# A change to a kernel

A Trainium2 kernel in raw Bass. Each change is traced through the code before it is run; then its result is given, and at the end why.

## The inputs

From the reference program:

~~~python
D_MODEL = 1024
BATCH = 1
SEQ = 512
DEPTH = 2
DEC_BATCH = 8
DEC_SEQ = 4
PAST_LEN = 4096
PAGE_SIZE = 128
N_A_LAYERS = DEPTH // 2
N_B_LAYERS = DEPTH - N_A_LAYERS
CONV_WIDTH = 31
D_FF = 4 * D_MODEL
N_HEADS = 8
QK_NOPE_DIM = 128
QK_ROPE_DIM = 64
V_HEAD_DIM = 128
Q_LORA = 768
KV_LORA = 256
ROPE_BASE = 10000.0
Q_BLOCK = 128
RMS_EPS = 1e-6
LN_EPS = 1e-5
ATTN_SCALE = (QK_NOPE_DIM + QK_ROPE_DIM) ** -0.5
kernel_name = 'yoco_conformer_conv_mla_decoder_step'
_drawn_inputs = setup_inputs
def setup_inputs(seed: int = 0) -> dict:
    key = jax.random.key(seed)
    ks = iter(jax.random.split(key, 40))
    f32 = jnp.float32
    n_pages = PAST_LEN // PAGE_SIZE
    n_used = DEC_BATCH * n_pages
    n_phys = (n_used * 5) // 4
    def nrm(shape, scale):
        return jax.random.normal(next(ks), shape, f32) * scale
    def gain(shape):
        return 1.0 + nrm(shape, 0.05)
    na, nbl = N_A_LAYERS, N_B_LAYERS
    d = D_MODEL
    page_table = jax.random.permutation(next(ks), n_phys)[:n_used].reshape(DEC_BATCH, n_pages).astype(jnp.int32)
    return {
        'x_prompt': nrm((BATCH, SEQ, d), 1.0),
        'x_sample': nrm((DEC_BATCH, DEC_SEQ, d), 1.0),
        'state_conv': nrm((na, DEC_BATCH, CONV_WIDTH - 1, d), 0.5),
        'cache_ckv': nrm((n_phys, PAGE_SIZE, KV_LORA), 1.0),
        'cache_kpe': nrm((n_phys, PAGE_SIZE, QK_ROPE_DIM), 1.0),
        'page_table': page_table,
        'g_mix': gain((DEPTH, d)),
        'g_ffn': gain((DEPTH, d)),
        'w_up': nrm((DEPTH, d, D_FF), d ** -0.5),
        'w_down': nrm((DEPTH, D_FF, d), 0.5 * D_FF ** -0.5),
        'w_pw1': nrm((na, d, 2 * d), d ** -0.5),
        'b_pw1': nrm((na, 2 * d), 0.02),
        'w_dw': nrm((na, CONV_WIDTH, d), CONV_WIDTH ** -0.5),
        'b_dw': nrm((na, d), 0.02),
        'g_cln': gain((na, d)),
        'b_cln': nrm((na, d), 0.02),
        'w_pw2': nrm((na, d, d), d ** -0.5),
        'b_pw2': nrm((na, d), 0.02),
        'g_kv_in': gain((d,)),
        'w_dkv': nrm((d, KV_LORA), d ** -0.5),
        'g_ckv': gain((KV_LORA,)),
        'w_kr': nrm((d, QK_ROPE_DIM), d ** -0.5),
        'w_uk': nrm((KV_LORA, N_HEADS, QK_NOPE_DIM), KV_LORA ** -0.5),
        'w_uv': nrm((KV_LORA, N_HEADS, V_HEAD_DIM), KV_LORA ** -0.5),
        'w_dq': nrm((nbl, d, Q_LORA), d ** -0.5),
        'g_q': gain((nbl, Q_LORA)),
        'w_uq': nrm((nbl, Q_LORA, N_HEADS * QK_NOPE_DIM), Q_LORA ** -0.5),
        'w_qr': nrm((nbl, Q_LORA, N_HEADS * QK_ROPE_DIM), Q_LORA ** -0.5),
        'w_o': nrm((nbl, N_HEADS * V_HEAD_DIM, d), (N_HEADS * V_HEAD_DIM) ** -0.5),
        'g_final': gain((d,)),
    }
def setup_inputs(seed=0):
    import zlib
    import numpy as np
    out = dict(_drawn_inputs(seed))
    spreads = {}
    factors = {'cache_ckv': 2.77,
     'cache_kpe': 5.254,
     'b_pw1': 2.716,
     'b_cln': 4.382,
     'b_pw2': 2.711,
     'g_q': 8.0}
    for name, (base, spread) in spreads.items():
        noise = np.random.default_rng([zlib.crc32(name.encode()), seed]).standard_normal(out[name].shape)
        drawn = base * np.exp(spread * noise) if base else spread * noise
        out[name] = __import__('jax').numpy.asarray(drawn.astype(out[name].dtype))
    for name, factor in factors.items():
        out[name] = (out[name] * factor).astype(out[name].dtype)
    return out
~~~

## The kernel

This version passes the check below. Parts that the changes do not touch are left out, as marked.

~~~python
from contextlib import ExitStack
import concourse.bass as bass
import numpy as np
from concourse import mybir
F32 = mybir.dt.float32
F32R = mybir.dt.float32r
I32 = mybir.dt.int32
ALU = mybir.AluOpType
ACT = mybir.ActivationFunctionType
AX = mybir.AxisListType
P = 128
D = 1024
DC = D // P
NP = 512
NB, NT = 8, 4
NS = NB * NT
T = NP + NS
HALF = T // 2
# ... lines 19 to 29 left out
NH = 8
ROPE = 64
QL, KL = 768, 256
QC, KC = QL // P, KL // P
# ... lines 34 to 37 left out
CPS = PAST // CK
NCH = NB * CPS
CB = 6
SETS = 4
SK = CK // 2
NSC = NCH // 2
SPB = CPS // 2
# ... lines 45 to 50 left out
VEC, at = {}, 0
# ... lines 52 to 57 left out
CON, at = {}, 0
# ... lines 59 to 62 left out
class Seq:
    def __init__(self, eng, sem, lag=0, n=0):
        self.eng, self.sem, self.n, self.lag, self.term = eng, sem, n - lag, 0, None
    def __call__(self, k=1):
        self.n += k
        if self.term is not None:
            self.eng.wait_ge(self.sem, self.term + self.n)
        elif self.n > 0:
            self.eng.wait_ge(self.sem, self.n)
# ... lines 72 to 76 left out
class Unit:
    def __init__(self, kind, n, nk, block=None, col=0, c=0, m=P):
        self.kind, self.n, self.nk, self.block, self.col, self.c, self.m = kind, n, nk, block, col, c, m
def plan():
    units, blocks = [], []
    def block(name, n, k, cols, dmas=1):
        blocks.append(dict(name=name, n=n, k=k, cols=cols, dmas=dmas, last=None))
# ... lines 84 to 92 left out
    for c in range(DC):
        b = block("pw1", c, DC, 2 * P, 2)
        units.extend([Unit("a", c, DC, b, 0), Unit("g", c, DC, b, P)])
# ... lines 96 to 98 left out
    units.append(Unit("kr", 0, DC, block("kr", 0, DC, P, 2), 0))
    pairs("dq", QC)
    uq = [None]
    def queries(h):
        if h % 2 == 0:
# ... lines 104 to 118 stand in the diff
        if x.block is not None:
            blocks[x.block]["last"] = u
    need = [0, 0]
    for n, b in enumerate(blocks):
        need[n % 2] += 16 * b["dmas"]
        b["landed"] = need[n % 2]
    return units, blocks
def decoder_program(nc, xT, hist, vecs, cons, rope_tab, rows0, page_table, cache_ckv, cache_kpe, w_pw1, w_pw2, w_up, w_down,
                    w_dkv, w_kr, w_dq, w_uq, w_qr, w_uk, w_ukT, w_uv, w_o,
                    o_y, o_convp, o_convs, o_ckv, o_kpe):
    units, blocks = plan()
    NU = len(units)
    at_u = {}
    for u, un in enumerate(units):
        at_u.setdefault((un.kind, un.n, un.c), u)
    U_PW2, U_KV, U_KR, U_DQ = at_u["pw2", 0, 0], at_u["dkv", 0, 0], at_u["kr", 0, 0], at_u["dq", 0, 0]
    U_WO = at_u["wo", 0, 0]
# ... lines 136 to 139 left out
    with ExitStack() as ctx:
        def sb(name, shape, dt=F32, to=ctx):
            return to.enter_context(nc.sbuf_tensor(name, shape, dt))
        def sem(name):
            return ctx.enter_context(nc.semaphore(name))
        x = sb("x", [P, DC, T])
        mh, ml = sb("mh", [P, DC, T], F32R), sb("ml", [P, DC, T], F32R)
        raw = sb("raw", [P, 2, DC * 2 * P])
        wh, wl = sb("wh", [P, 2, D], F32R), sb("wl", [P, 2, D], F32R)
        t0, t1 = sb("t0", [P, T]), sb("t1", [P, T])
        sq = sb("sq", [P, 2, T])
        acc = sb("acc", [P, T])
        rstd = sb("rstd", [P, T])
        vec, con = sb("vec", [P, NVEC]), sb("con", [P, NCON])
        qs = sb("qs", [P, KC + 2, NB, NS])
# ... lines 155 to 160 left out
        ps = ctx.enter_context(nc.psum_tensor("ps", [P, 8, 512], F32))
        first_half = ExitStack()
        xh, xl = sb("xh", [P, DC, T], F32R, first_half), sb("xl", [P, DC, T], F32R, first_half)
# ... lines 164 to 169 left out
        mean, acc2 = sb("mean", [P, T], F32, conv_mem), sb("acc2", [P, T], F32, conv_mem)
        invd = sb("invd", [P, P], F32, conv_mem)
        sm, var, rs = sb("sm", [P, 5, 2], F32, conv_mem), sb("var", [P, 5], F32, conv_mem), sb("rs", [P, 5], F32, conv_mem)
        tap = sb("tap", [P, NB, NT, TAPS], F32, conv_mem)
        conv_mem.close()
        att_mem = ExitStack()
        wukT, wuk = sb("wukT", [P, NH, KL], F32, att_mem), sb("wuk", [P, KC, NH, P], F32, att_mem)
# ... lines 177 to 183 stand in the diff
        kv_mem = ExitStack()
        kv, rk = sb("kv", [P, 3, T], F32, kv_mem), sb("rk", [P, T], F32, kv_mem)
        kv_mem.close()
        pth, ptl = sb("pth", [P, 10 * P], F32R, att_mem), sb("ptl", [P, 10 * P], F32R, att_mem)
        att_mem.close()
# ... lines 189 to 207 left out
        kt = sb("kt", [P, 10, SK], F32, smp_mem)
# ... lines 209 to 216 left out
        s_vec, s_con, s_hist, s_idx, s_att = (sem(n) for n in ("s_vec", "s_con", "s_hist", "s_idx", "s_att"))
        s_x = [sem(f"s_x{i}") for i in range(4)]
        w_in = [sem("w_in0"), sem("w_in1")]
        w_hi, w_lo = sem("w_hi"), sem("w_lo")
        mm, freed = sem("mm"), sem("freed")
        src, hi, lo = sem("src"), sem("hi"), sem("lo")
        sq_src, sq_out, sq_used = sem("sq_src"), sem("sq_out"), sem("sq_used")
        sum_mm, root, recip = sem("sum_mm"), sem("root"), sem("recip")
        setup = sem("setup")
        dve_at, act_at, pool_at = sem("dve_at"), sem("act_at"), sem("pool_at")
        gate_in, gate = sem("gate_in"), sem("gate")
        u_out = sem("u_out")
        diag_out, conv_mm, conv_used = sem("diag_out"), sem("conv_mm"), sem("conv_used")
        part_act, part_dve, fold_mm = sem("part_act"), sem("part_dve"), sem("fold_mm")
        half_sum, half_mm, mean_out = sem("half_sum"), sem("half_mm"), sem("mean_out")
        stat_in, mean_mm, small_mm, var_out, rs_out, rs_mm = (
            sem(n) for n in ("stat_in", "mean_mm", "small_mm", "var_out", "rs_out", "rs_mm"))
        y_in = sem("y_in")
        rot = sem("rot")
        kcopy = sem("kcopy")
        vn_mm, k_hi, v_hi = sem("vn_mm"), sem("k_hi"), sem("v_hi")
        sc_mm, sc_max, pr_exp, pr_out = sem("sc_mm"), sem("sc_max"), sem("pr_exp"), sem("pr_out")
        pt_mm, pt_hi, pt_lo = sem("pt_mm"), sem("pt_hi"), sem("pt_lo")
        pv_mm, pv_hi, pv_lo = sem("pv_mm"), sem("pv_hi"), sem("pv_lo")
        qn_out, qa_mm = sem("qn_out"), sem("qa_mm")
        c_in = [sem(f"c_in{i}") for i in range(CB)]
        kt_mm, kt_act, kt_dve = sem("kt_mm"), sem("kt_act"), sem("kt_dve")
        ks_mm, ks_max, ks_exp = sem("ks_mm"), sem("ks_max"), sem("ks_exp")
        kp_mm, kp_out = sem("kp_mm"), sem("kp_out")
        ko_mm, ko_out = sem("ko_mm"), sem("ko_out")
        n_mm, n_max, n_exp, n_pt, n_out = (sem(n) for n in ("n_mm", "n_max", "n_exp", "n_pt", "n_out"))
        zeros = sem("zeros")
        e_in, e_diff, e_exp, e_wn, e_fold, e_mm, e_out = (
            sem(n) for n in ("e_in", "e_diff", "e_exp", "e_wn", "e_fold", "e_mm", "e_out"))
        s_mm, s_hi, s_lo = sem("s_mm"), sem("s_hi"), sem("s_lo")
        y_out, y_out2, s_out = sem("y_out"), sem("y_out2"), sem("s_out")
        ident = con[:, CON["ident"]:CON["ident"] + P]
        ones = con[:, CON["ones"]:CON["ones"] + P]
        cos, sin = rope[:, 0, :], rope[:, 1, :]
# ... lines 256 to 266 left out
        def halves(ap):
            return ap.rearrange("p (a b) -> p a b", a=2)
        def acc_of(u):
            return ps[:, 2 * (u % 2):2 * (u % 2) + 2, 0:HALF]
        def f32(ap):
            return ap.bitcast(F32)
# ... lines 273 to 278 left out
        def keys_at(n):
            return ps[:, RING[n % 4], :]
# ... lines 281 to 288 left out
        qns = acc[:, 0:NH * NS].rearrange("p (h s) -> p h s", s=NS)
        def weight(w, u):
            un = units[u]
            return w[:, u % 2, 0:un.nk * un.m].rearrange("p (c m) -> p c m", c=un.nk)
        def weight_raw(u):
            un = units[u]
            if un.kind == "uk":
                return wuk[:, :, un.n, :]
            if un.kind == "uv":
                return wuv[:, :, 2 * un.n:2 * un.n + 2, :].rearrange("p c h m -> p c (h m)")
            b = blocks[un.block]
            place = raw[:, un.block % 2, 0:b["k"] * b["cols"]].rearrange("p (c m) -> p c m", c=b["k"])
            return place[:, :, un.col:un.col + P]
        NORMS = [DC, DC, DC, DC, KC, QC, DC, DC]
# ... lines 303 to 309 stand in the diff
            def place_of(n):
                b = blocks[n]
                return raw[:, n % 2, 0:b["k"] * b["cols"]].rearrange("p (c m) -> p c m", c=b["k"])
# ... lines 313 to 380 left out
        def _(pool):
# ... lines 382 to 426 left out
            def gather(j):
                if j >= CB:
                    pool.wait_ge(ko_mm, 1 + (j - CB) // 2 + 1)
                at = rows[:, j // CPS, j % CPS:j % CPS + 1]
# ... lines 431 to 460 left out
            for c in range(DC - YP, DC):
                pf.tensor_tensor(yo[:, c, :], yo[:, c, :], rstd[:, :], ALU.mult).then_inc(y_out2, 1)
        @block.scalar
        def _(act):
            af = nc.scalar
# ... lines 466 to 468 left out
            def load_roots():
                af.activation(eps[:, 2:3], eps[:, 0:1], ACT.Sqrt).then_inc(act_at, 1)
                own()
            def high(u, landed=None, over=None):
# ... lines 473 to 477 left out
                if u >= 2:
                    act.wait_ge(mm, u - 1 if over is None else over)
                af.activation(weight(wh, u), weight_raw(u), ACT.Copy).then_inc(w_hi, 1)
            def ahead(u):
                if u + 2 < NU:
                    high(u + 2)
            def split_hi(dst, a, scale=1.0):
                af.activation(dst, a, ACT.Copy, scale=scale).then_inc(hi, 1)
            nsq = [0]
            def square(a):
                lo_sq()
                af.activation(sq[:, nsq[0] % 2, :], a, ACT.Square).then_inc(sq_out, 1)
                nsq[0] += 1
            def root_of(dim, e=0, to=None):
# ... lines 492 to 500 stand in the diff
                    square(v[:, k, :])
            def partial(c):
                act.wait_ge(conv_mm, c + 1)
                if c > 0:
                    act.wait_ge(fold_mm, c)
                for i in range(2):
                    af.activation(vst[:, i, :], ps[:, conv_bank(c) + i, :], ACT.Copy).then_inc(part_act, 1)
# ... lines 508 to 521 left out
            for c in range(DC):
# ... lines 523 to 526 left out
                af.activation(t1[:, :], t1[:, :], ACT.Sigmoid, bias=V("b_pw1", DC + c)).then_inc(gate, 1)
# ... lines 528 to 544 left out
            def new_x(u, dst, g):
                ahead(u)
                c = units[u].n
                act.wait_ge(freed, u + 1)
# ... lines 549 to 571 left out
            act.wait_ge(mm, U_KV)
            for c in range(KC):
                ahead(U_KV + c)
                for k in range(c * DC // KC, (c + 1) * DC // KC):
                    split_hi(mh[:, k, :], x[:, k, :], V("g_mix1", k))
            for c in range(KC):
                act.wait_ge(freed, U_KV + c + 1)
                square(kv[:, c, :])
            def low_rank(c):
                ahead(U_DQ + c)
                act.wait_ge(freed, U_DQ + c + 1)
                split_hi(xh[:, c, :], t0[:, :], V("g_q", c))
# ... lines 584 to 590 stand in the diff
            src_(3)
            for c in range(KC):
                split_hi(kh[:, c, :], kv[:, c, 0:NP])
            for part in (slice(0, 64), slice(64, P)):
                at = slice(0, 2) if part.start == 0 else slice(2, 4)
                split_hi(kr[part, at, :], kv[part, KC, 0:NP].unsqueeze(1).to_broadcast([64, 2, NP]))
            af.activation(k_new[:, :, :], kv[:, :, NP:T], ACT.Copy).then_inc(kcopy, 1)
            for c in range(2, QC):
# ... lines 599 to 609 stand in the diff
                for e in range(2):
                    for half in range(2):
                        af.activation(
                            qs[64 * half:64 * half + 64, KC + half, :, NT * (2 * n + e):NT * (2 * n + e + 1)],
# ... lines 614 to 633 stand in the diff
                    p = pr[:, POFF[i]:POFF[i] + P * (i + 1)]
# ... lines 635 to 641 stand in the diff
            rotary(0)
            rotary_samples(0)
            project(0)
            for h in range(NH):
                softmax()
                if h + 1 < NH:
                    if (h + 1) % 2 == 0:
                        rotary((h + 1) // 2)
# ... lines 650 to 676 stand in the diff
            def folded_out(b):
# ... lines 678 to 684 stand in the diff
                              accum_out=stn[:, n, 1:2]).then_inc(n_exp, 1)
            keys(0, (4, 6))
            act.wait_ge(n_pt, 1)
            af.activation(pn[:, :, :].rearrange("p a b -> p (a b)"), ps[0:NS, 5, 0:2 * P], ACT.Copy).then_inc(n_out, 1)
            keys(0, (8,))
            for i in range(NSC):
# ... lines 691 to 698 left out
                af.activation(pts[:, :, :].rearrange("p a b -> p (a b)"), ps[:, 5, :], ACT.Copy).then_inc(kp_out, 1)
# ... lines 700 to 705 left out
            af.activation(mh[:, :, NP:T], ps[:, 5, 0:NH * NS].rearrange("p (h s) -> p h s", s=NS), ACT.Copy).then_inc(s_hi, 1)
# ... lines 707 to 710 left out
            for c in range(DC):
                u = LASTF[1] + DC + c
                ahead(u)
                act.wait_ge(freed, u + 1)
                square(x[:, c, :])
                af.activation(yo[:, c, :], x[:, c, :], ACT.Copy, scale=V("g_final", c)).then_inc(y_in, 1)
            root_of(D)
        @block.vector
        def _(dve):
# ... lines 720 to 722 left out
            def link(ins):
                ins.then_inc(dve_at, 1)
                own()
# ... lines 726 to 748 left out
            def scaled(u, dst):
                dve.wait_ge(mm, u + 1)
                df.tensor_tensor(halves(dst), acc_of(u), halves(rstd[:, :]), ALU.mult).then_inc(freed, 1)
                dve.wait_ge(freed, u + 1)
# ... lines 753 to 923 left out
            nrot = [0]
            def turn(dst):
                nrot[0] += 4
                dve.wait_ge(s_att, 64)
                dve.wait_ge(rot, nrot[0])
                df.tensor_tensor(t1[:, :], t1[:, :], sin, ALU.mult).then_inc(dve_at, 1)
                df.tensor_tensor(t0[:, :], t0[:, :], cos, ALU.mult).then_inc(dve_at, 1)
                own(2)
                df.tensor_tensor(dst, t0[:, :], t1[:, :], ALU.add).then_inc(src, 1)
# ... lines 933 to 940 left out
            dve.wait_ge(src, FB * DC + 1)
            low_rank(0)
            reciprocal(rk[:, :])
            for c in range(KC):
                df.scalar_tensor_tensor(kv[:, c, :], kv[:, c, :], V("g_ckv", c), rk[:, :], ALU.mult, ALU.mult).then_inc(src, 1)
# ... lines 946 to 948 left out
            for c in range(KC):
                low(kl[:, c, :], kv[:, c, 0:NP], kh[:, c, :])
            hi_(2)
            nlo[0] += 2
            df.tensor_tensor(kr[0:64, 2, :], kv[0:64, KC, 0:NP], f32(kr[0:64, 0, :]), ALU.subtract).then_inc(lo, 1)
            df.tensor_tensor(kr[64:P, 1, :], kv[64:P, KC, 0:NP], f32(kr[64:P, 2, :]), ALU.subtract).then_inc(lo, 1)
            for c in range(2, QC):
                low_rank(c)
                add_square(False)
# ... lines 958 to 965 stand in the diff
                df.tensor_tensor(xl[0:64, QC, 0:NP], t0[64:P, 0:NP], f32(xl[64:P, QC, 0:NP]), ALU.subtract).then_inc(lo, 1)
            def project(h):
                if h > 0:
                    low_done()
                    dve.wait_ge(qn_out, h)
                scaled(PROJ[h], tq)
                low(xl[:, QC + 1, :], tq, xh[:, QC + 1, :])
                df.tensor_copy(qns[:, h, :], tq[:, NP:T]).then_inc(qn_out, 1)
            khi_, vhi_ = Seq(dve, k_hi), Seq(dve, v_hi)
# ... lines 975 to 988 stand in the diff
                for i in (3, 2, 1, 0):
                    sc_()
                    df.tensor_tensor_reduce(out=prob(i), in0=ps[:, SBANK[i], 0:P * (i + 1)], in1=mask_prompt(i), scale=-SCALE, scalar=BIG,
                                            op0=ALU.add, op1=ALU.min, accum_out=stat[:, 0, i:i + 1]).then_inc(sc_max, 1)
            def normed():
                exp_(4)
                link(df.reciprocal(stat[:, 2, :], stat[:, 1, :]))
# ... lines 996 to 1003 stand in the diff
                softmax()
                normed()
                if h + 1 < NH:
# ... lines 1007 to 1009 left out
                for g in range(3):
                    pth_()
                    df.tensor_tensor(ptl[:, TGROUPS[g]], ps[:, 4 + g, 0:TGROUPS[g].stop - TGROUPS[g].start], f32(pth[:, TGROUPS[g]]),
# ... lines 1013 to 1028 stand in the diff
                dve.wait_ge(zeros, 5)
                at, g = SPB * (b % 2), NS * (b % SETS)
                for s in range(SETS):
                    df.tensor_copy(e_g[:, s, :, :], st[NS * s:NS * (s + 1), at:at + SPB, :]).then_inc(e_in, 1)
                df.tensor_copy(e_g[:, SETS, 0, :], stn[g:g + NS, b // SETS, :]).then_inc(e_in, 1)
            def folds(b):
# ... lines 1035 to 1037 left out
                for s in range(SETS):
                    df.tensor_tensor(fold_w[NS * s:NS * (s + 1), b % 2, :, :], ident32.unsqueeze(1).to_broadcast([NS, SPB, NS]),
                                     wn[:, s, :].unsqueeze(2).to_broadcast([NS, SPB, NS]), ALU.mult).then_inc(e_fold, 1)
                g = b % SETS
                df.tensor_scalar(fold_new[NS * g:NS * (g + 1), g, :], ident32, wn[:, SETS, 0:1], None, ALU.mult).then_inc(e_fold, 1)
            def weights(b):
                dve.wait_ge(e_in, (SETS + 1) * (b + 1))
                link(df.tensor_reduce(e_m[:, 0:1], e_g[:, :, :, 0], AX.XY, ALU.max))
                df.tensor_scalar(e_d[:, :, :], e_g[:, :, :, 0], e_m[:, 0:1], None, ALU.subtract).then_inc(e_diff, 1)
                dve.wait_ge(e_exp, b + 1)
                link(df.tensor_tensor(e_t[:, :, :], e_w[:, :, :], e_g[:, :, :, 1], ALU.mult))
                link(df.tensor_reduce(e_m[:, 1:2], e_t[:, :, :], AX.XY, ALU.add))
                link(df.reciprocal(e_m[:, 2:3], e_m[:, 1:2]))
                if b > 0:
                    dve.wait_ge(e_fold, (SETS + 1) * b)
                df.tensor_scalar(wn[:, :, :], e_w[:, :, :], e_m[:, 2:3], None, ALU.mult).then_inc(e_wn, 1)
            def values_out(i):
                dve.wait_ge(ko_mm, i + 2)
# ... lines 1056 to 1067 stand in the diff
                    df.tensor_copy(onew[:, :, :].rearrange("p a b -> p (a b)"), ps[:, 6, :]).then_inc(ko_out, 1)
                else:
                    values_out(i - 1)
                if i >= SPB and i % SPB == 0:
# ... lines 1072 to 1074 left out
                m = st[:, i % SETS, 0:1]
                link(df.tensor_reduce(m, ps[:, 3 + i % 2, :], AX.X, ALU.max))
                df.tensor_scalar(nmx[:, i % SETS:i % SETS + 1], m, -SCALE, None, ALU.mult).then_inc(ks_max, 1)
# ... lines 1078 to 1086 stand in the diff
                new_x(U_WO + c, xl2, xh2, "g_ffn1")
            reciprocal()
            mlp(1)
            for c in range(DC):
                u = LASTF[1] + DC + c
                dve.wait_ge(mm, u + 1)
                df.tensor_tensor(halves(x[:, c, :]), acc_of(u), halves(x[:, c, :]), ALU.add).then_inc(freed, 1)
# ... lines 1094 to 1097 left out
            for c in range(DC - YP):
                df.tensor_tensor(yo[:, c, :], yo[:, c, :], rstd[:, :], ALU.mult).then_inc(y_out, 1)
        @block.tensor
        def _(pe):
            tf = nc.tensor
            lo_, root_ = Seq(pe, lo), Seq(pe, root, 1)
            nsum = [0]
            def begin(u, split=None, free=None):
                pe.wait_ge(w_lo, u + 1 if split is None else split)
                if u >= 2:
                    pe.wait_ge(freed, u - 1 if free is None else free)
            def product(u, ah, al, fresh=False, split=None, free=None, cols=None):
                begin(u, split, free)
                hw, lw = weight(wh, u), weight(wl, u)
                nk = units[u].nk
                cols = cols or [(h, slice(h * HALF, (h + 1) * HALF), HALF) for h in range(2)]
                for k in range(nk):
                    if fresh:
                        lo_()
                    for n, (w, a) in enumerate(((hw, ah), (hw, al), (lw, ah))):
                        for bank, part, width in cols:
                            m = tf.matmul(ps[:, 2 * (u % 2) + bank, 0:width], w[:, k, :], a[:, k, part],
                                          start=(k == 0 and n == 0), stop=(k == nk - 1 and n == 2))
                m.then_inc(mm, 1)
            def sums():
                nsum[0] += 1
                pe.wait_ge(sq_used, sum(NORMS[:nsum[0]]))
                root_()
                for h in range(2):
                    m = tf.matmul(ps[:, 6 + h, 0:HALF], ones, acc[:, h * HALF:(h + 1) * HALF], start=True, stop=True)
                m.then_inc(sum_mm, 1)
# ... lines 1129 to 1208 left out
            for j in range(5):
                at = slice(0, P) if j < 4 else slice(P - NS, P)
# ... lines 1211 to 1234 left out
            sums()
            product(U_KV + 1, xh, xl)
            product(U_KR, xh, xl)
            lo_(DC)
            product(U_DQ, mh, ml)
            sums()
            for c in range(1, QC):
                product(U_DQ + c, mh, ml)
# ... lines 1243 to 1254 stand in the diff
                m.then_inc(mm, 1)
            def scores(h):
                lo_(3 if h % 2 == 0 else 1)
                pe.wait_ge(freed, UK[h] + 1)
                e = h % 2
                for i in (3, 2, 1, 0):
                    if i == 0 and h > 0:
                        pe.wait_ge(pv_lo, h)
                    q, n = slice(i * P, (i + 1) * P), P * (i + 1)
                    out = ps[:, SBANK[i], 0:n]
                    tf.matmul(out, xh[:, QC + 1, q], knh[:, 0:n], start=True, stop=False)
                    tf.matmul(out, xh[:, QC + 1, q], knl[:, 0:n], start=False, stop=False)
                    tf.matmul(out, xl[:, QC + 1, q], knh[:, 0:n], start=False, stop=False)
                    qr = (xh, xl)[e][:, QC, q]
                    tf.matmul(out, qr, kr[:, 3 * e, 0:n], start=False, stop=False)
                    tf.matmul(out, qr, kr[:, 2 - e, 0:n], start=False, stop=True).then_inc(sc_mm, 1)
            def turned(h):
                pe.wait_ge(pr_out, 4 * h + 4)
                for j in range(4):
                    for i in range(j, 4):
                        at = (3 * P if j == 3 else 0) + (i - j) * P
                        at = at - P if j == 3 else at
                        m = tf.transpose(ps[:, 4 + min(j, 2), at:at + P],
                                         pr[:, POFF[i] + j * P:POFF[i] + (j + 1) * P], ident)
# ... lines 1279 to 1325 stand in the diff
                for g in groups:
                    j, k = 2 * i + g // 5, g % 5
                    if k == 0:
                        pe.wait_ge(c_in[j % CB], 32 * (j // CB + 1))
                    n = 10 * i + g
                    if n >= 4:
                        pe.wait_ge((kt_act, kt_dve)[n % 2], (n - 4) // 2 + 1)
                    for q in range(4):
                        a = (rotaries(j)[:, 2 * q * ROPE:2 * (q + 1) * ROPE] if k == 4 else
# ... lines 1335 to 1340 stand in the diff
                pe.wait_ge(kt_dve, 5 * (i + 1))
                for c in range(3):
                    for s in range(SETS):
                        q = qs[:, c if c < KC else KC + s % 2, b, :]
                        k = kt[:, 5 * (s // 2) + (2 * (s % 2) + c if c < KC else 4), :]
                        m = tf.matmul(ps[NS * s:NS * (s + 1), 3 + i % 2, :], q, k, start=(c == 0), stop=(c == 2))
# ... lines 1347 to 1374 left out
            def probs_turned(i):
# ... lines 1376 to 1378 left out
                for q in range(SETS):
                    m = tf.transpose(ps[:, 5, q * P:(q + 1) * P], ss[:, q * P:(q + 1) * P], ident)
                m.then_inc(kp_mm, 1)
            def values(i):
                pe.wait_ge(kp_out, i + 1)
                pe.wait_ge(ko_out, i + 1)
                for q in range(SETS):
                    for s in range(SETS):
                        r = 2 * q + s % 2
# ... lines 1388 to 1397 stand in the diff
            for i in range(NSC):
                if i >= SPB and i % SPB == 1:
# ... lines 1400 to 1419 stand in the diff
def kernel(x_prompt, x_sample, state_conv, cache_ckv, cache_kpe, page_table, g_mix, g_ffn, w_up, w_down,
           w_pw1, b_pw1, w_dw, b_dw, g_cln, b_cln, w_pw2, b_pw2, g_kv_in, w_dkv, g_ckv, w_kr, w_uk, w_uv,
           w_dq, g_q, w_uq, w_qr, w_o, g_final):
# ... lines 1423 to 1425 left out
    features = lambda a: n(a).reshape(-1, P).T
# ... lines 1427 to 1442 left out
    ins = dict(
# ... lines 1444 to 1452 left out
    ins = {k: np.ascontiguousarray(a) for k, a in ins.items()}
# ... lines 1454 to 1465 left out
~~~

## The check

Each version is built for the chip and then run in the instruction-level simulator with its race detector on. The run must end, and the outputs must be finite and agree with the reference within bounds. A version can fail by a data race, a semaphore race, a deadlock, NaN or inf, wrong values, a read of memory that it has not written, or a refusal by the build. The simulator fills memory that was never written with NaN and refuses most reads of bytes that still belong to an earlier tile.

## Change 1, to the kernel above

~~~diff
--- before.py
+++ after.py
@@ -104,15 +104,14 @@
             units.append(Unit("qr", h // 2, QC, block("qr", h // 2, QC, P), 0))
             uq[0] = block("uq", h, QC, 2 * P)
         units.append(Unit("uq", h, QC, uq[0], (h % 2) * P))
-    def keys_values(h):
-        units.append(Unit("uk", h, KC))
-        if h % 2 == 0:
-            units.append(Unit("uv", h // 2, KC, m=2 * P))
-    keys_values(0)
+    units.append(Unit("uk", 0, KC))
+    units.extend([Unit("uv", 0, KC, c=a, m=2 * P) for a in range(2)])
     queries(0)
     for h in range(1, NH):
         queries(h)
-        keys_values(h)
+        units.append(Unit("uk", h, KC))
+        if (h + 1) // 2 < NH // 2:
+            units.append(Unit("uv", (h + 1) // 2, KC, c=(h + 1) % 2, m=2 * P))
     pairs("wo", DC)
     mlp(1)
     for u, x in enumerate(units):
@@ -177,7 +176,7 @@
         kh, kl = sb("kh", [P, KC, NP], F32R, att_mem), sb("kl", [P, KC, NP], F32R, att_mem)
         kr = sb("kr", [P, 4, NP], F32R, att_mem)
         knh, knl = sb("knh", [P, NP], F32R, att_mem), sb("knl", [P, NP], F32R, att_mem)
-        vh, vl = sb("vh", [P, 2, 4, 2 * P], F32R, att_mem), sb("vl", [P, 2, 4, 2 * P], F32R, att_mem)
+        vv = sb("vv", [P, 2, 2, 4, 2 * P], F32R, att_mem)
         pr = sb("pr", [P, 10 * P], F32, att_mem)
         rope = sb("rope", [P, 2, T], F32, att_mem)
         stat = sb("stat", [P, 3, 4], F32, att_mem)
@@ -303,7 +302,7 @@
         PROJ = [at_u["uq", h, 0] for h in range(NH)]
         QR = [at_u["qr", n, 0] for n in range(NH // 2)]
         UK = [at_u["uk", h, 0] for h in range(NH)]
-        UV = [at_u["uv", n, 0] for n in range(NH // 2)]
+        UV = [[at_u["uv", n, a] for a in range(2)] for n in range(NH // 2)]
         block = ctx.enter_context(nc.Block())
         @block.sync
         def _(sp):
@@ -492,9 +491,11 @@
                 root_in()
                 af.activation(halves(to or rstd[:, :]), SUMS, ACT.Sqrt, bias=eps[:, e:e + 1],
                               scale=1.0 / dim).then_inc(root, 1)
-            def rotate():
+            def rotate(u):
                 for k in range(4):
-                    af.activation(t1[32 * k:32 * k + 32, :], t0[32 * (k ^ 1):32 * (k ^ 1) + 32, :], ACT.Copy).then_inc(rot, 1)
+                    to, of = slice(32 * k, 32 * k + 32), slice(32 * (k ^ 1), 32 * (k ^ 1) + 32)
+                    a = t0[of, :] if u == U_KR else ps[of, 2 * (u % 2):2 * (u % 2) + 2, 0:HALF]
+                    af.activation(t1[to, :] if u == U_KR else halves(t1[to, :]), a, ACT.Copy).then_inc(rot, 1)
             def squares_after(c):
                 for k in STAT_AFTER.get(c, ()):
                     sq_in()
@@ -584,7 +585,7 @@
                 square(t0[:, :])
             ahead(U_KR)
             act.wait_ge(freed, U_KR + 1)
-            rotate()
+            rotate(U_KR)
             low_rank(0)
             root_of(KL, 0, rk[:, :])
             low_rank(1)
@@ -599,11 +600,12 @@
                 low_rank(c)
             def rotary(n):
                 ahead(QR[n])
-                act.wait_ge(freed, QR[n] + 1)
-                rotate()
+                act.wait_ge(mm, QR[n] + 1)
+                rotate(QR[n])
                 src_()
                 split_hi(xh[0:64, QC, 0:NP], t0[0:64, 0:NP])
                 split_hi(xl[64:P, QC, 0:NP], t0[64:P, 0:NP])
+                ahead(PROJ[2 * n])
             def rotary_samples(n):
                 if n == 0:
                     act.wait_ge(zeros, 2)
@@ -614,20 +616,32 @@
                             t0[64 * e:64 * e + 64, NP:T].rearrange("p (b t) -> p b t", t=NT),
                             ACT.Copy).then_inc(kcopy, 1)
             def project(h):
-                ahead(PROJ[h])
+                if h % 2 == 1:
+                    ahead(PROJ[h])
                 act.wait_ge(freed, PROJ[h] + 1)
                 split_hi(xh[:, QC + 1, :], tq)
             def keys_high(h):
                 ahead(UK[h])
                 act.wait_ge(mm, UK[h] + 1)
                 af.activation(knh[:, :], ps[:, 2 * (UK[h] % 2), :], ACT.Copy).then_inc(k_hi, 1)
-            def values_high(n):
-                ahead(UV[n])
-                act.wait_ge(mm, UV[n] + 1)
-                for g in range(2):
-                    af.activation(vh[:, n % 2, 2 * g:2 * g + 2, :].rearrange("p a b -> p (a b)"),
-                                  ps[:, 2 * (UV[n] % 2) + g, :], ACT.Copy).then_inc(v_hi, 1)
+            def values_high(n, a):
+                u = UV[n][a]
+                ahead(u)
+                act.wait_ge(mm, u + 1)
+                af.activation(vv[:, n % 2, 0, 2 * a:2 * a + 2, :].rearrange("p a b -> p (a b)"),
+                              ps[:, 2 * (u % 2), :], ACT.Copy).then_inc(v_hi, 1)
             max_, pt_, pv_ = Seq(act, sc_max), Seq(act, pt_mm), Seq(act, pv_mm)
+            def queries_s():
+                act.wait_ge(qa_mm, 1)
+                for c in range(KC):
+                    af.activation(qs[:, c, :, :].rearrange("p b (h t) -> p h b t", t=NT),
+                                  ps[:, 3, c * NH * NS:(c + 1) * NH * NS].rearrange("p (h b t) -> p h b t", h=NH, t=NT), ACT.Copy).then_inc(kcopy, 1)
+            def keys(i, groups):
+                if i >= NSC:
+                    return
+                for g in groups:
+                    act.wait_ge(kt_mm, 10 * i + g + 1)
+                    af.activation(kt[:, g, :], keys_at(10 * i + g), ACT.Copy).then_inc(kt_act, 1)
             def softmax():
                 for i in (3, 2, 1, 0):
                     max_()
@@ -635,7 +649,8 @@
                     af.activation(p, p, ACT.Exp, bias=stat[:, 0, i:i + 1], scale=-1.0,
                                   accum_out=stat[:, 1, i:i + 1]).then_inc(pr_exp, 1)
             keys_high(0)
-            values_high(0)
+            values_high(0, 0)
+            values_high(0, 1)
             act.wait_ge(vn_mm, 1)
             af.activation(v_new[:, :], ps[0:NS, 5, 0:KL], ACT.Copy).then_inc(kcopy, 1)
             root_of(QL)
@@ -650,27 +665,21 @@
                     project(h + 1)
                 if h == 0:
                     act.wait_ge(s_out, 64)
+                if h == NH - 1:
+                    queries_s()
                 for g in range(3):
                     pt_()
                     af.activation(pth[:, TGROUPS[g]], ps[:, 4 + g, 0:TGROUPS[g].stop - TGROUPS[g].start], ACT.Copy).then_inc(pt_hi, 1)
                 if h + 1 < NH:
                     keys_high(h + 1)
-                    if (h + 1) % 2 == 0:
-                        values_high((h + 1) // 2)
+                    if h // 2 + 1 < NH // 2:
+                        values_high(h // 2 + 1, h % 2)
+                else:
+                    keys(0, (0, 2))
                 pv_()
                 af.activation(mh[:, h, 0:NP], ps[:, 7, :], ACT.Copy).then_inc(pv_hi, 1)
                 if h + 1 < NH and (h + 1) % 2 == 0:
                     rotary_samples((h + 1) // 2)
-            act.wait_ge(qa_mm, 1)
-            for c in range(KC):
-                af.activation(qs[:, c, :, :].rearrange("p b (h t) -> p h b t", t=NT),
-                              ps[:, 4, c * NH * NS:(c + 1) * NH * NS].rearrange("p (h b t) -> p h b t", h=NH, t=NT), ACT.Copy).then_inc(kcopy, 1)
-            def keys(i, groups):
-                if i >= NSC:
-                    return
-                for g in groups:
-                    act.wait_ge(kt_mm, 10 * i + g + 1)
-                    af.activation(kt[:, g, :], keys_at(10 * i + g), ACT.Copy).then_inc(kt_act, 1)
             def weights_out(b):
                 act.wait_ge(e_diff, b + 1)
                 af.activation(e_w[:, :, :], e_d[:, :, :], ACT.Exp, scale=SCALE).then_inc(e_exp, 1)
@@ -678,7 +687,6 @@
                 act.wait_ge(e_mm, b + 1)
                 af.activation(os_[:, :, :, NT * b:NT * b + NT].rearrange("p c h t -> p (c h) t"),
                               folded_at(2 * b + 2).rearrange("p (a t) -> p a t", t=NT), ACT.Copy).then_inc(e_out, 1)
-            keys(0, (0, 2))
             act.wait_ge(n_max, 2)
             for n in range(2):
                 af.activation(sn[:, n, :], sn[:, n, :], ACT.Exp, bias=nmxn[:, n:n + 1], scale=SCALE,
@@ -958,8 +966,14 @@
             def rotary(n):
                 if n > 0:
                     dve.wait_ge(kcopy, 2 + 4 * n)
-                scaled(QR[n], t0[:, :])
-                turn(t0[:, :])
+                u = QR[n]
+                nrot[0] += 4
+                dve.wait_ge(mm, u + 1)
+                link(df.tensor_tensor(halves(t0[:, :]), acc_of(u), halves(cos), ALU.mult))
+                dve.wait_ge(rot, nrot[0])
+                df.tensor_tensor(t1[:, :], t1[:, :], sin, ALU.mult).then_inc(freed, 1)
+                dve.wait_ge(freed, u + 1)
+                df.tensor_tensor(t0[:, :], t0[:, :], t1[:, :], ALU.add).then_inc(src, 1)
                 hi_(2)
                 nlo[0] += 2
                 df.tensor_tensor(xh[64:P, QC, 0:NP], t0[0:64, 0:NP], f32(xh[0:64, QC, 0:NP]), ALU.subtract).then_inc(lo, 1)
@@ -975,14 +989,17 @@
             def keys_low(h):
                 khi_()
                 df.tensor_tensor(knl[:, :], ps[:, 2 * (UK[h] % 2), :], f32(knh[:, :]), ALU.subtract).then_inc(freed, 1)
-            def values_low(n):
-                for g in range(2):
-                    vhi_()
-                    at = (slice(None), n % 2, slice(2 * g, 2 * g + 2), slice(None))
-                    ins = df.tensor_tensor(vl[at].rearrange("p a b -> p (a b)"), ps[:, 2 * (UV[n] % 2) + g, :],
-                                           f32(vh[at].rearrange("p a b -> p (a b)")), ALU.subtract)
-                ins.then_inc(freed, 1)
+            def values_low(n, a):
+                vhi_()
+                high, low_ = (vv[:, n % 2, k, 2 * a:2 * a + 2, :].rearrange("p a b -> p (a b)") for k in range(2))
+                df.tensor_tensor(low_, ps[:, 2 * (UV[n][a] % 2), :], f32(high), ALU.subtract).then_inc(freed, 1)
             sc_, exp_, pth_, pvh_ = Seq(dve, sc_mm), Seq(dve, pr_exp), Seq(dve, pt_hi), Seq(dve, pv_hi)
+            def keys(i, groups):
+                if i >= NSC:
+                    return
+                for g in groups:
+                    dve.wait_ge(kt_mm, 10 * i + g + 1)
+                    df.tensor_copy(kt[:, g, :], keys_at(10 * i + g)).then_inc(kt_dve, 1)
             def prob(i):
                 return pr[:, POFF[i]:POFF[i] + P * (i + 1)]
             def softmax():
@@ -996,8 +1013,11 @@
                 for i in (3, 2, 1, 0):
                     df.tensor_scalar(prob(i), prob(i), stat[:, 2, i:i + 1], None, ALU.mult).then_inc(pr_out, 1)
             keys_low(0)
-            values_low(0)
+            values_low(0, 0)
+            values_low(0, 1)
             reciprocal()
+            for table in (cos, sin):
+                link(df.tensor_tensor(table, table, rstd[:, :], ALU.mult))
             rotary(0)
             project(0)
             for h in range(NH):
@@ -1013,16 +1033,12 @@
                                      ALU.subtract).then_inc(pt_lo, 1)
                 if h + 1 < NH:
                     keys_low(h + 1)
-                    if (h + 1) % 2 == 0:
-                        values_low((h + 1) // 2)
+                    if h // 2 + 1 < NH // 2:
+                        values_low(h // 2 + 1, h % 2)
+                else:
+                    keys(0, (1,))
                 pvh_()
                 df.tensor_tensor(ml[:, h, 0:NP], ps[:, 7, :], f32(mh[:, h, 0:NP]), ALU.subtract).then_inc(pv_lo, 1)
-            def keys(i, groups):
-                if i >= NSC:
-                    return
-                for g in groups:
-                    dve.wait_ge(kt_mm, 10 * i + g + 1)
-                    df.tensor_copy(kt[:, g, :], keys_at(10 * i + g)).then_inc(kt_dve, 1)
             def collect(b):
                 dve.wait_ge(ks_exp, SPB * (b + 1))
                 dve.wait_ge(n_exp, 2)
@@ -1056,12 +1072,11 @@
                 if i >= SETS:
                     dve.wait_ge(e_mm, (i - SETS) // SPB + 1)
                 df.tensor_copy(oc[:, i % SETS, :], ps[:, 6, 0:KL]).then_inc(ko_out, 1)
-            keys(0, (1, 3))
             dve.wait_ge(n_mm, 1)
             link(df.tensor_tensor(sn[:, :, :], ps[:, 4, 0:2 * NS].rearrange("p (a b) -> p a b", a=2), mask_new, ALU.min))
             link(df.tensor_reduce(stn[:, :, 0], sn[:, :, :], AX.X, ALU.max))
             df.tensor_scalar(nmxn[:, :], stn[:, :, 0], -SCALE, None, ALU.mult).then_inc(n_max, 2)
-            keys(0, (5, 7, 9))
+            keys(0, (3, 5, 7, 9))
             for i in range(NSC):
                 if i == 0:
                     dve.wait_ge(ko_mm, 1)
@@ -1078,9 +1093,9 @@
                 keys(i + 1, (1, 3, 5, 7, 9))
                 if i % SPB == SPB - 1:
                     collect(i // SPB)
-            values_out(NSC - 1)
             weights(NB - 1)
             folds(NB - 1)
+            values_out(NSC - 1)
             dve.wait_ge(s_hi, 1)
             df.tensor_tensor(ml[:, :, NP:T], ps[:, 5, 0:NH * NS].rearrange("p (h s) -> p h s", s=NS), f32(mh[:, :, NP:T]), ALU.subtract).then_inc(s_lo, 1)
             for c in range(DC):
@@ -1243,12 +1258,12 @@
             whole = [(0, slice(0, NP), NP)]
             def keys_product(h):
                 product(UK[h], kh, kl, cols=whole)
-            def values_product(n):
-                u = UV[n]
+            def values_product(n, a):
+                u = UV[n][a]
                 begin(u)
                 hw, lw = weight(wh, u), weight(wl, u)
-                for j in range(4):
-                    out = ps[:, 2 * (u % 2) + j // 2, (j % 2) * 2 * P:(j % 2 + 1) * 2 * P]
+                for j in (2 * a, 2 * a + 1):
+                    out = ps[:, 2 * (u % 2), (j % 2) * 2 * P:(j % 2 + 1) * 2 * P]
                     for c in range(KC):
                         for m_, (k, w) in enumerate(((kh, hw), (kh, lw), (kl, hw))):
                             m = tf.matmul(out, k[:, c, j * P:(j + 1) * P], w[:, c, :], start=(c == 0 and m_ == 0), stop=(c == KC - 1 and m_ == 2))
@@ -1279,47 +1294,23 @@
                     if j != 2:
                         m.then_inc(pt_mm, 1)
             def outputs(h):
-                pe.wait_ge(freed, UV[h // 2] + 1)
+                pe.wait_ge(freed, UV[h // 2][1] + 1)
                 for j in range(4):
                     if j < 3:
                         pe.wait_ge(pt_lo, 3 * h + j + 1)
                     at = slice(TOFF[j], TOFF[j] + TW[j])
                     out = ps[:, 7, j * P:NP]
-                    v_ = (slice(None), (h // 2) % 2, j, slice((h % 2) * P, (h % 2 + 1) * P))
-                    tf.matmul(out, vh[v_], pth[:, at], start=(j == 0), stop=False)
-                    tf.matmul(out, vh[v_], ptl[:, at], start=False, stop=False)
-                    m = tf.matmul(out, vl[v_], pth[:, at], start=False, stop=(j == 3))
+                    vh, vl = (vv[:, (h // 2) % 2, k, j, (h % 2) * P:(h % 2 + 1) * P] for k in range(2))
+                    tf.matmul(out, vh, pth[:, at], start=(j == 0), stop=False)
+                    tf.matmul(out, vh, ptl[:, at], start=False, stop=False)
+                    m = tf.matmul(out, vl, pth[:, at], start=False, stop=(j == 3))
                 m.then_inc(pv_mm, 1)
-            lo_(6)
-            keys_product(0)
-            values_product(0)
-            for c in range(KC):
-                m = tf.transpose(ps[0:NS, 5, c * P:(c + 1) * P], kv[:, c, NP:T], ident)
-            m.then_inc(vn_mm, 1)
-            lo_(4)
-            product(QR[0], xh, xl)
-            sums()
-            product(PROJ[0], xh, xl)
-            pe.wait_ge(root, 6)
-            pe.wait_ge(kcopy, 2)
-            for h in range(NH):
-                scores(h)
-                if h + 1 < NH:
-                    if (h + 1) % 2 == 0:
-                        product(QR[(h + 1) // 2], xh, xl)
-                    product(PROJ[h + 1], xh, xl)
-                turned(h)
-                if h + 1 < NH:
-                    keys_product(h + 1)
-                    if (h + 1) % 2 == 0:
-                        values_product((h + 1) // 2)
-                outputs(h)
-            pe.wait_ge(qn_out, NH)
-            for c in range(KC):
-                for h in range(NH):
-                    m = tf.matmul(ps[:, 4, (c * NH + h) * NS:(c * NH + h + 1) * NS], wukT[:, h, c * P:(c + 1) * P], qns[:, h, :], start=True, stop=True)
-            m.then_inc(qa_mm, 1)
-            pe.wait_ge(pv_lo, NH)
+            def queries_s():
+                pe.wait_ge(qn_out, NH)
+                for c in range(KC):
+                    for h in range(NH):
+                        m = tf.matmul(ps[:, 3, (c * NH + h) * NS:(c * NH + h + 1) * NS], wukT[:, h, c * P:(c + 1) * P], qns[:, h, :], start=True, stop=True)
+                m.then_inc(qa_mm, 1)
             def keys(i, groups):
                 if i >= NSC:
                     return
@@ -1335,6 +1326,35 @@
                              latents(j)[:, (2 * q + k // 2) * KL + (k % 2) * P:(2 * q + k // 2) * KL + (k % 2 + 1) * P])
                         m = tf.transpose(keys_at(n)[:, q * P:(q + 1) * P], a, ident)
                     m.then_inc(kt_mm, 1)
+            lo_(6)
+            keys_product(0)
+            values_product(0, 0)
+            values_product(0, 1)
+            for c in range(KC):
+                m = tf.transpose(ps[0:NS, 5, c * P:(c + 1) * P], kv[:, c, NP:T], ident)
+            m.then_inc(vn_mm, 1)
+            lo_(4)
+            sums()
+            product(QR[0], xh, xl)
+            product(PROJ[0], xh, xl)
+            pe.wait_ge(root, 6)
+            pe.wait_ge(kcopy, 2)
+            for h in range(NH):
+                scores(h)
+                if h + 1 < NH:
+                    if (h + 1) % 2 == 0:
+                        product(QR[(h + 1) // 2], xh, xl)
+                    product(PROJ[h + 1], xh, xl)
+                if h + 1 == NH:
+                    queries_s()
+                turned(h)
+                if h + 1 < NH:
+                    keys_product(h + 1)
+                    if h // 2 + 1 < NH // 2:
+                        values_product(h // 2 + 1, h % 2)
+                else:
+                    keys(0, range(3))
+                outputs(h)
             def scores_s(i):
                 b = i // SPB
                 pe.wait_ge(kt_act, 5 * (i + 1))
@@ -1388,10 +1408,24 @@
                         m = tf.matmul(ps[NS * s:NS * (s + 1), 6, 0:KL], pts[:, q, NS * s:NS * (s + 1)],
                                       latents(2 * i + s // 2)[:, r * KL:(r + 1) * KL], start=(q == 0), stop=(q == SETS - 1))
                 m.then_inc(ko_mm, 1)
-            keys(0, range(4))
+            def out_first(u, ks):
+                begin(u)
+                hw, lw = weight(wh, u), weight(wl, u)
+                for k in ks:
+                    for n, (w, a) in enumerate(((hw, mh), (hw, ml), (lw, mh))):
+                        tf.matmul(ps[:, 2 * (u % 2), 0:HALF], w[:, k, :], a[:, k, 0:HALF],
+                                  start=(k == 0 and n == 0), stop=(k == DC - 1 and n == 2))
+            def out_second(u):
+                hw, lw = weight(wh, u), weight(wl, u)
+                for k in range(DC):
+                    for n, (w, a) in enumerate(((hw, mh), (hw, ml), (lw, mh))):
+                        m = tf.matmul(ps[:, 2 * (u % 2) + 1, 0:HALF], w[:, k, :], a[:, k, HALF:T],
+                                      start=(k == 0 and n == 0), stop=(k == DC - 1 and n == 2))
+                m.then_inc(mm, 1)
             pe.wait_ge(kcopy, 2 + 4 * NH // 2 + KC)
             scores_new()
-            keys(0, range(4, 8))
+            pe.wait_ge(pv_lo, NH)
+            keys(0, range(3, 8))
             probs_new()
             keys(0, range(8, 10))
             values_new()
@@ -1400,20 +1434,29 @@
                     pe.wait_ge(e_out, i // SPB)
                 scores_s(i)
                 keys(i + 1, range(6))
+                if i == NSC - 1:
+                    out_first(U_WO, range(6))
                 probs_turned(i)
                 keys(i + 1, range(6, 10))
                 if i >= SPB and i % SPB == 0:
                     folded(i // SPB - 1)
+                if i == NSC - 1:
+                    out_first(U_WO, range(6, DC))
                 values(i)
+            out_first(U_WO + 1, range(3))
             folded(NB - 1)
+            out_first(U_WO + 1, range(3, 5))
             pe.wait_ge(e_out, NB)
             pe.wait_ge(kp_out, NSC)
             for h in range(NH):
                 for k in range(KC):
                     m = tf.matmul(ps[:, 5, h * NS:(h + 1) * NS], wuv[:, k, h, :], os_[:, k, h, :], start=(k == 0), stop=(k == KC - 1))
             m.then_inc(s_mm, 1)
+            out_first(U_WO + 1, range(5, DC))
             pe.wait_ge(s_lo, 1)
-            for c in range(DC):
+            for c in range(2):
+                out_second(U_WO + c)
+            for c in range(2, DC):
                 product(U_WO + c, mh, ml)
             mlp(1, xh2, xl2)
             sums()
~~~

### Trace

1. Hunks in order.
- plan: "uv" units split by `c=a`; order uk0, uv(0,0), uv(0,1), qr0, uq0, then per head.
- `vh`, `vl` merge into `vv` of the same bytes; `UV[n][a]`.
- ACT `rotate(u)` reads PSUM; `rotary` waits on `mm`; `ahead(PROJ)` moves; `values_high(n,a)`; `queries_s` reads bank 3; `keys(0,(0,2))` moves into head 7.
- DVE `rotary` rewritten; `values_low(n,a)`; `cos` and `sin` scaled by `rstd`; `keys(0,(1,))` in head 7; `values_out(NSC-1)` later.
- PE `values_product(n,a)` uses one bank; `sums()` before `QR[0]`; `queries_s` writes bank 3; `keys(0, range(3))` in head 7; `pv_lo` wait later; `out_first`/`out_second` split two "wo" units.

2. Plan against PE order. Plan h=1: uq1, uk1, uv(1,0), since (1+1)//2=1 and c=0. PE trip 0 issues PROJ[1], UK[1], `values_product(1,0)`. Plan h=2: qr1, uq2, uk2, uv(1,1), as in PE trip 1. Plan h=6 gives uv(3,1), and h=7 gives none (4<4 is false); PE trip 6 has 6//2+1=4, also none. `mm` and `freed` each get one increment per unit in that order. `outputs(h)` waits on `UV[h//2][1]`, which comes earlier on PE, and slot `n % 2` of `vv` was last read two pairs back. The order holds.

3. Unit numbers. With UK[0]=a, the values are a+1 and a+2, QR[0]=a+3, PROJ[0]=a+4, PROJ[1]=a+5. `acc_of(u)` is banks 2(u%2) and 2(u%2)+1, columns 0:272.

4. New ACT `rotary(n)`: `ahead(QR[n])`, then `act.wait_ge(mm, QR[n] + 1)`, then four Copies reading `ps[of, 2*(u%2):2*(u%2)+2, 0:HALF]`, one 32-partition quadrant each, in both banks. ScalarE may read PSUM, and the partition offset between input and output is the one `rotate` already used for SBUF quadrants.

5. New DVE `rotary(n)`: `dve.wait_ge(mm, u + 1)`, then `link(df.tensor_tensor(halves(t0), acc_of(u), halves(cos), mult))`, which reads the same two banks on all 128 partitions. It has one PSUM input, which is legal. `dve.wait_ge(rot, nrot[0])` comes only after this instruction.

6. Does anything order the reads of steps 4 and 5? For n=0, DVE first runs `reciprocal()`, which depends on ACT's `root_of(QL)`, issued before ACT's `rotary(0)`. That puts DVE after the root and not after the Copies. ACT waits only on `mm` and on what `high` waits for. `high(QR[n]+2)` waits for `mm >= QR[n]+1`, the same count, plus lines left out.
For n=1, both engines are released by the `mm` increment of `product(QR[1])`. DVE's `kcopy >= 6` concerns `rotary_samples(0)` only. ACT's `src_()` comes after the Copies.
Before the change, ACT waited on `freed` and read `t0` from SBUF, so only DVE read those banks. Now ScalarE and VectorE read one bank and quadrant with no edge between them. The Trainium skill, "PSUM — Partial Sum Buffer", states that any two engines on the same bank and quadrant at once raise a collision error, reads against reads included, and that colliding readers get wrong data. This is a bank conflict, and it is structural on all four pairs. It is first met at `rotary(0)`.

7. Write of `t1` by ACT against DVE's earlier reads. The last reader is the add `t0 + t1`, which increments `src`. ACT's `src_()` in the previous `rotary` (or `src_(3)` for U_KR) waits on it, so this is ordered. DVE's `t1*sin` waits for `rot` = 8 at n=0 (4 from U_KR plus 4), then 12, 16, 20, matching four increments per call. `freed` now fires after both readers of the banks are done, so PE's reuse at u+2 is covered.

8. Write of `t0` by DVE. For n>0, `kcopy >= 2+4n` covers `rotary_samples(n-1)`, and `hi_(2)` covered the splits. For n=0, ACT's last reader is `square(t0)` in `low_rank(5)`, whose sum feeds the root that `reciprocal()` follows. For ACT's reads, these orderings close it.

9. Arithmetic. The old form was (acc·rstd)·cos + swap(acc·rstd)·sin. `rstd` comes from a matmul with `ones`, so it is equal across partitions, and folding it into the tables gives the same product. U_KR's `turn` uses the unscaled tables earlier on DVE, followed by `own(2)`. No later printed line reads `cos` or `sin`. `rstd` stays fixed through attention, so the values agree.

10. `ahead(PROJ[0])` at the end of ACT `rotary(0)` is `high(a+6)`, waiting for `mm >= a+5`, the PROJ[0] product. PE's `begin(a+4)` needs `w_lo >= a+5` and `freed >= a+3`. `high(a+4)` was issued in `values_high(0,1)`, and `freed` comes from `values_low(0,1)`. The high order stays ascending. The lines where `w_lo` is incremented are left out.
`sums()` before `QR[0]` needs `sq_used` and an earlier root, and neither depends on QR. The printed lines show no cycle.

11. `queries_s` writes bank 3, columns 0:512 (2·8·32), after `qn_out >= 8`. The final units are uq7, uk7, wo0. If UK[7] is odd, it uses bank 2 and PROJ[7] uses banks 0 and 1. If UK[7] is even, PROJ[7] uses banks 2 and 3, and its reader `scaled` precedes the `qn_out` increment. Earlier units are covered by `scores(7)` waiting on `freed >= UK[7]+1`. `SBANK` is left out, so an overlap with head 7's score banks is not settled.

12. `keys(0, range(3))` writes `RING[0..2]` after `turned(7)` and waits only on `c_in`. ACT then writes `kt[:, 0]` and `kt[:, 2]` after the `pth` copies, and DVE writes `kt[:, 1]` before `pvh_()`. `kt` belongs to `smp_mem`, allocated after `att_mem.close()`, while `outputs(7)` still reads `vv`, `pth` and `ptl`. `RING` and the `smp_mem` layout are left out, so a later race here cannot be judged. The `kcopy` count of 2+16+2=20 is still reached, before ACT's `keys`.

13. DVE key order is 1, 3, 5, 7, 9, with the `n_mm` wait after key 1. PE `scores_new` precedes keys 3 to 7. Key 4 needs `kt_act >= 1`, and key 5 needs `kt_dve >= 1`, both given in head 7. Key 7 needs key 3, which follows `n_mm`. No wait loops back.

14. `out_first` reads `mh`/`ml` columns 0:272, all prompt columns, written before `pv_lo >= 8`. `out_second` reads columns 272:544 after `s_lo`. Each bank carries one group, with `start` at k=0. In `out_first`, wo0 and wo1 take banks 0 and 2, while `scores_s(NSC-1)` uses bank 3 or 4. Whether `RING` or `folded_at` share banks 0 or 2 lies in left-out lines. `begin(U_WO+1)` needs its weight split before `mm` of wo0; `high(U_WO+1)` comes from `ahead(UK[7])` with `mm >= U_WO`, which is met.

15. Weighing. The unordered ScalarE and VectorE reads of `acc_of(QR[n])` in step 6 have no edge on any schedule and come first, at `rotary(0)`. The open places in steps 11, 12 and 14 come later and would also most likely appear as races. A pass remains possible if the detector lets two reads of one bank through. The forecast is a data race in the form of a PSUM bank conflict.

Verdict before the run: it fails with a data race (chance of passing: 24 in 100).

### Result

The version failed with a data race.

~~~text
PsumBankConflict: PSUM bank conflict (core 0): DVE READ(ps) and the earlier Activation READ(ps) both use PSUM bank 0, partitions 0-31, and nothing orders them: the earlier instruction is Activation instruction #276 and engine DVE is only synchronized with Activation instructions through #273.
Prior Instruction I-1548 : ACT Activation out=[dt.float32@t1_set+17408:[[544, 32], [1, 544]]] in=[dt.float32@ps_set:[[4096, 32], [512, 2], [1, 272]], 0, 1, 0] func=ActivationFunctionType.Copy  update:S[rot]++1
Current Instruction I-3244 : DVE TensorTensor wait:S[mm]>=101 out=[dt.float32@t0_set:[[544, 128], [1, 544]]] in=[dt.float32@ps_set:[[4096, 128], [512, 2], [1, 272]], dt.float32@rope_set:[[1088, 128], [1, 544]]] op=AluOpType.mult  update:S[dve_at]++1
~~~

## Trying a fix

Step 6 found this. The Activation read of bank 0 is a `rotate(QR[0])` Copy updating `rot`, and the DVE read is the `acc_of(u)`-times-`cos` product released by `mm` >= 101. DVE's wait on `rot` comes only afterwards, and it has to precede that PSUM read.

~~~diff
--- before.py
+++ after.py
@@ -970,6 +970,6 @@
                 nrot[0] += 4
                 dve.wait_ge(mm, u + 1)
+                dve.wait_ge(rot, nrot[0])
                 link(df.tensor_tensor(halves(t0[:, :]), acc_of(u), halves(cos), ALU.mult))
-                dve.wait_ge(rot, nrot[0])
                 df.tensor_tensor(t1[:, :], t1[:, :], sin, ALU.mult).then_inc(freed, 1)
                 dve.wait_ge(freed, u + 1)
~~~

`rot` reaches 8, 12, 16 and 20 only after the four Copies of each call, so every DVE read of these banks follows them. ACT's Copies need `mm` and its own earlier waits, nothing from this DVE call, so no cycle forms; `freed` still follows both readers. The remaining risk is a fault hidden behind this one: early writes of `kt` in head 7, or `out_first` sharing banks 0 and 2 with `folded_at`, which rest on left-out lines. Chance of passing: 85 in 100.

The patched version passed the check.

The pass confirms the cause: DVE's cos product now starts only after ACT's four Copies of the same banks, in all four calls. The patched version was not run on a chip. The patch cures the fault with one wait moved up. It gives up the cos product's freedom to run beside the Copies, which the bank rule forbids anyway, and keeps the rest of the change.

## Why change 1 failed

The rule comes from the Trainium skill, "PSUM — Partial Sum Buffer": two engines may not access one bank and quadrant at once, reads against reads included. In the original kernel ACT rotated `t0` in SBUF after `freed`, so only DVE read these banks.

On a chip (not run) the values could be wrong too: where the two reads overlap in time, the skill page reports status 1004 and says colliding readers mostly get wrong data.

The trace in hindsight. Step 6 decided it, with the right pair of reads and the right rule. `mm>=101` fits `rotary(0)` if `mlp(0)` has 64 units, which lies in left-out lines.

Step 9 is false in "No later printed line reads `cos` or `sin`": DVE's `rotary(n)` reads both scaled tables for n = 0 to 3. Its conclusion on values stands.

The result settles step 15's doubt: the detector refuses two engines' unordered reads of one bank and quadrant. Steps 11, 12 and 14 rested on the left-out `SBANK`, `RING`, `folded_at` and `smp_mem` layout, and step 10 on the left-out `w_lo` lines. The patched version keeps that code unchanged and passes, so the simulator found no fault there; on a chip, not run.

To carry over. When a change gives a PSUM result a second reader on another engine, and the two reads share a bank and quadrant, check that semaphore waits order the two readers, directly or through a chain. A shared wait on the matmul's semaphore orders neither after the other, and ScalarE and VectorE reads of one bank and quadrant collide when they overlap in time.
